# A change to a kernel

A Trainium2 kernel in raw Bass. Each change is traced through the code before it is run; then its result is given, and at the end why.

## The inputs

From the reference program:

~~~python
D_MODEL = 1024
BATCH = 1
SEQ = 2048
DEPTH = 1
PL_DIM = 256
MIX_WIDTH = D_MODEL
DIFF_WIDTH = MIX_WIDTH // 2
RWKV_WIDTH = MIX_WIDTH - DIFF_WIDTH
DIFF_HEAD_DIM = 64
DIFF_HEADS = DIFF_WIDTH // (2 * DIFF_HEAD_DIM)
RWKV_HEAD = 64
RWKV_HEADS = RWKV_WIDTH // RWKV_HEAD
D_DECAY_LORA = 64
D_AAA_LORA = 64
D_GATE_LORA = 160
IN_COLS = 3 * DIFF_WIDTH + 3 * RWKV_WIDTH
ROPE_THETA = 10000.0
Q_BLOCK = 128
NORM_EPS = 1e-6
SUBLN_EPS = 1e-5
GN_EPS = 64e-5
N_GROUPS = 4
EXPERTS_PER_GROUP = 8
N_EXPERTS = N_GROUPS * EXPERTS_PER_GROUP
TOP_K = 2
D_EXPERT = 512
MOE_BLOCK = 128
MAX_POS_OFFSET = 1024
kernel_name = "hymba_diffattn_rwkv7_hmoe_block"
~~~

The reference program's inputs, by name, type and shape:

~~~text
x: float32 [1, 2048, 1024]
p: float32 [1, 1, 2048, 256]
positions: int32 [1, 2048]
attn_norm_g: float32 [1, 1024]
w_in: float32 [1, 1024, 3072]
q_norm_g: float32 [1, 64]
k_norm_g: float32 [1, 64]
lambda_q1: float32 [1, 64]
lambda_k1: float32 [1, 64]
lambda_q2: float32 [1, 64]
lambda_k2: float32 [1, 64]
diff_out_g: float32 [1, 128]
mu_rkv: float32 [1, 3, 512]
mu_wag: float32 [1, 3, 1024]
w0: float32 [1, 512]
w_lora_a: float32 [1, 1024, 64]
w_lora_b: float32 [1, 64, 512]
a0: float32 [1, 512]
a_lora_a: float32 [1, 1024, 64]
a_lora_b: float32 [1, 64, 512]
g_lora_a: float32 [1, 1024, 160]
g_lora_b: float32 [1, 160, 512]
k_k: float32 [1, 512]
k_a: float32 [1, 512]
r_k: float32 [1, 8, 64]
gn_w: float32 [1, 512]
gn_b: float32 [1, 512]
w_out: float32 [1, 1024, 1024]
moe_norm_g: float32 [1, 1024]
w_group: float32 [1, 1024, 4]
w_expert_router: float32 [1, 4, 1024, 8]
w_gate: float32 [1, 32, 1024, 512]
w_up: float32 [1, 32, 1024, 512]
w_down: float32 [1, 32, 512, 1024]
w_pl: float32 [1, 256, 1024]
pl_norm_g: float32 [1, 1024]
pl_gate_norm_g: float32 [1, 1024]
w_pl_gate: float32 [1, 1024, 1024]
~~~

## The kernel

This version passes the check below. Parts that the changes do not touch are left out, as marked.

~~~python
import math
from contextlib import ExitStack, nullcontext
import numpy as np
import concourse.bass as bass
from concourse import mybir
F32 = mybir.dt.float32
I32 = mybir.dt.int32
BF16 = mybir.dt.bfloat16
U32 = mybir.dt.uint32
ALU = mybir.AluOpType
ACT = mybir.ActivationFunctionType
AX = mybir.AxisListType
P = 128
SEQ, D = 2048, 1024
TILES = SEQ // P
KD = D // P
# ... lines 17 to 25 left out
BANK = 512
# ... lines 27 to 33 left out
def phase_project(nc, t, ident):
    KP = KD // W_PIECES
    order = []
# ... lines 37 to 49 left out
    BANKS = 4
# ... lines 51 to 59 left out
    with ExitStack() as ctx:
        sb = lambda n, s, d=F32: ctx.enter_context(nc.sbuf_tensor(n, s, d))
        sems = []
        def sem(name):
            sems.append(t["semctx"].enter_context(nc.semaphore(name)))
            return sems[-1]
        ps = lambda n, s: ctx.enter_context(nc.psum_tensor(n, s, F32))
        w2 = [[sb(f"w_in_part{s}{k}", [P, KD, BANK]) for k in range(2)] for s in range(3)]
# ... lines 68 to 70 left out
        gain = sb("attn_gain", [P, D])
        hT = [sb(f"hnT{s}", [P, KD, P + 1]) for s in range(2)]
# ... lines 73 to 93 left out
        pT = ps("p_hT", [P, 2, BANK]); pZ = ps("p_z", [P, BANKS, BANK]); pL = ps("p_l1", [P, BANK]); pLT = ps("p_l1T", [P, BANK])
        x_in = [sem(f"A_x_in{s}") for s in range(2)]
        w_raw = [sem(f"A_w_raw{n}") for n in range(W_PIECES)]
        w_high = sem("A_w_high"); w_low = sem("A_w_low")
# ... lines 98 to 102 left out
        hT_psum = sem("A_hT_psum"); hTa = sem("A_hT_lo"); hTd = sem("A_hT_hi"); h_high = sem("A_h_high"); h_low = sem("A_h_low")
# ... lines 104 to 120 left out
        def landing(n):
            room = (qsq, by_cos, by_sin, qkT) if n < 3 * W_PIECES else (x_sb[0], x_sb[1], hT[0], hT[1])
            room = room[n % W_PIECES][:]
            flat = room if len(room.shape) == 2 else room.rearrange("p a b -> p (a b)")
# ... lines 125 to 259 left out
        def _(act):
            def split(n):
# ... lines 262 to 350 left out
        def _(dve):
            def split(n):
                c, k = piece(n)
                dve.wait_ge(w_high, n + 1)
                part = lambda b: w_part(c, b)[:, k, :].bitcast(F32R)
# ... lines 356 to 366 left out
            def low(i):
                dve.wait_ge(h_high, i + 1)
                part = lambda k: hs[i % 3][:, k, :, :].bitcast(F32R)
# ... lines 370 to 463 left out
            def rotate(i):
# ... lines 465 to 473 left out
                flat = lambda x: x.rearrange("p g (h d) -> p (g h) d", h=2)
# ... lines 475 to 611 left out
def phase_attention(nc, t, ident, spent=()):
# ... lines 613 to 634 left out
    with ExitStack() as ctx:
        sb = lambda n, s, d=F32: ctx.enter_context(nc.sbuf_tensor(n, s, d))
        sem = lambda n: t["semctx"].enter_context(nc.semaphore(n))
        ps = lambda n, s: ctx.enter_context(nc.psum_tensor(n, s, F32))
# ... lines 639 to 664 left out
        def part(h, row):
# ... lines 666 to 715 left out
        def _(act):
# ... lines 717 to 745 left out
            def turned(n):
                for h, u in combined_beside(n):
                    copy_aT(h, u)
                    if u == 0 and h >= 1:
                        take_o(h - 1)
# ... lines 751 to 834 left out
        def _(pe):
# ... lines 836 to 868 left out
            def turn(g, u):
                n = UNIT0[g] + u
                pe.wait_ge(attn_done, n + 1)
                if n >= 1:
                    pe.wait_ge(Tc_done, n)
                for b in range(U[g][u] // P):
                    last = nc.tensor.transpose(pT[:, b * P:(b + 1) * P], prob[g % 2][0][:, u * BANK + b * P:u * BANK + (b + 1) * P], ident[:])
                last.then_inc(T_done, 1)
# ... lines 877 to 906 left out
        self.sem, self.at = sem, {n: k + 1 for k, n in enumerate(names)}
# ... lines 908 to 932 left out
BANKS = 6
# ... lines 934 to 943 left out
def phase_rwkv(nc, t, ident):
    with ExitStack() as ctx:
        sb = lambda n, s, d=F32: ctx.enter_context(nc.sbuf_tensor(n, s, d))
        sem = lambda n: t["semctx"].enter_context(nc.semaphore(n))
# ... lines 948 to 964 left out
        S = [two(f"c_S{k}", [P, 4, DH]) for k in range(2)]
# ... lines 966 to 969 left out
        ps = ctx.enter_context(nc.psum_tensor("p_ring", [P, 8, BANK], F32))
        z_in = [sem(f"C_z_in{k}") for k in range(2)]; g_in = [sem(f"C_g_in{k}") for k in range(2)]; par = sem("C_params"); o_out = sem("C_out")
        cs_p = sem("C_masks"); passed = sem("C_passed")
        PE = Events(sem("C_pe"), PE_JOBS); AC = Events(sem("C_act"), ACT_EV)
# ... lines 974 to 1341 left out
        def _(pe):
            pe.wait_ge(cs_p, 1)
            def step(i, s, what, j):
# ... lines 1345 to 1364 left out
                def job(name, make, *waits):
# ... lines 1366 to 1380 left out
                def each(name, hs, mm, *waits):
# ... lines 1382 to 1385 left out
                    job(name, make, *waits)
                def chunked(name, hs, mm, *waits):
# ... lines 1388 to 1392 left out
                    job(name, make, *waits)
                def cols(b, h, w):
                    return b[:, h * w:(h + 1) * w]
                def at(h):
# ... lines 1397 to 1489 left out
GROUPS, PER_GROUP = 4, 8
EXPERTS = GROUPS * PER_GROUP
DX = 512
KX = DX // P
BLOCKS = 2 * SEQ // P + EXPERTS
SLOTS = 3
DOWN_SLOTS = 2
# ... lines 1497 to 1500 left out
PL = 256
# ... lines 1502 to 1509 left out
def known(i):
    return i if isinstance(i, int) else None
# ... lines 1512 to 1515 left out
def load_matrix(sp, t, dst, name, e, landed):
    sp.dma_start(dst, t[name][bass.ds(e, 1)].rearrange("o (k p) n -> p (o k) n", p=P)).then_inc(landed, 16)
def split_high(nc, high, src):
    return nc.scalar.copy(high, src)
def split_low(nc, low, src, high):
    return nc.vector.tensor_tensor(low, src, high, ALU.subtract)
def matmul_split(nc, out, lhsT, rhs, steps, start=True, stop=True):
    for k in range(steps):
        for n, (a, b) in enumerate(PARTS):
            last = nc.tensor.matmul(out, lhsT(a, k), rhs(b, k), start=(start and k == 0 and n == 0),
                                    stop=(stop and k == steps - 1 and n == len(PARTS) - 1))
    return last
class Rsqrt:
    def __init__(self, pool, sb, name, steps_done):
# ... lines 1530 to 1532 left out
        for n, v in enumerate((1.0 / D, NORM_EPS, -0.5)):
            pool.memset(self.c[:, n:n + 1], v)
        pool.drain()
    def __call__(self, out, total, i, done):
        pool = self.pool
        if known(i) != 0:
            pool.wait_ge(done, i)
        pool.tensor_tensor(self.ms[:], total, self.c[:, 0:1], ALU.mult).then_inc(self.steps_done, 1)
        pool.wait_ge(self.steps_done, i * 2 + 1)
# ... lines 1542 to 1556 stand in the diff
        s_w = [sem(f"D_w_out{h}") for h in range(2)]; w_high = sem("D_w_high"); w_low = sem("D_w_low"); s_par = sem("D_params")
        mix_in = [sem(f"D_mix_in{s}") for s in range(2)]; x_in = [sem(f"D_x_in{s}") for s in range(2)]
        mT_psum = sem("D_mixT_psum"); mT_a = sem("D_mixT_lo"); mT_d = sem("D_mixT_hi"); out_done = sem("D_out")
        x1_half = [sem(f"D_x1_half{h}") for h in range(2)]; x1_done = sem("D_x1"); ss_done = sem("D_ss"); rstd_done = sem("D_rstd"); h2_done = sem("D_h2"); h2_out = [sem(f"D_h2_store{s}") for s in range(2)]; x1_out = [sem(f"D_x1_store{s}") for s in range(2)]; zeroed = sem("D_zeros"); z_out = sem("D_zero_blocks")
        hT_psum = sem("D_h2T_psum"); hT_a = sem("D_h2T_lo"); hT_d = sem("D_h2T_hi"); lg_psum = sem("D_logits_psum"); lg_sb = sem("D_logits")
        passed = sem("D_passed")
        block = ctx.enter_context(nc.Block())
        @block.sync
        def _(sp):
            def load_mix(i, s):
                sp.dma_start(mix[s][:], t["mix"][bass.ds(i * P, P), :]).then_inc(mix_in[s], 16)
            def load_x(i, s):
                sp.dma_start(x[s][:], t["x"][bass.ds(i * P, P), :]).then_inc(x_in[s], 16)
# ... lines 1570 to 1576 left out
            sp.dma_start(gain[:], t["moe_norm_g"].partition_broadcast(P)).then_inc(s_par, 16)
            with nc.allow_non_contiguous_dma(reason="144 KB of router weights, once"):
                sp.dma_start(wr[:, :, 0:GROUPS], t["w_group"].rearrange("(k p) g -> p k g", p=P)).then_inc(s_par, 16)
                for g in range(GROUPS):
                    a = GROUPS + g * PER_GROUP
                    sp.dma_start(wr[:, :, a:a + PER_GROUP], t["w_expert_router"][g].rearrange("(k p) e -> p k e", p=P)).then_inc(s_par, 16)
            def step(i, s):
                more = known(i) is None or i < TILES - 2
# ... lines 1585 to 1587 left out
                sp.dma_start(t["y"][bass.ds(i * 2 * P + BLOCKS // 2 * P, 2 * P), :].rearrange("(b p) n -> p b n", p=P),
                             zeros[:].unsqueeze(1).broadcast_to([P, 2, D])).then_inc(z_out, 16)
                sp.wait_ge(x1_done, i + 1)
                sp.dma_start(t["x1"][bass.ds(i * P, P), :], x1[s][:]).then_inc(x1_out[s], 16)
                if more:
# ... lines 1593 to 1598 stand in the diff
            for s in range(2):
                sp.wait_ge(h2_out[s], 8 * TILES)
# ... lines 1601 to 1611 left out
        def _(act):
            def copy_mT(i, s):
                act.wait_ge(mT_psum, i + 1)
                split_high(nc, mixT[s][0][:].rearrange("p (a k) n -> p a (k n)", a=2), p_mT[:]).then_inc(mT_a, 1)
            def copy_hT(i):
                act.wait_ge(hT_psum, i + 1)
                nc.scalar.copy(h2T[:, 0:4, :], p_hT[:, 0, :].rearrange("p (k n) -> p k n", k=4)).then_inc(hT_a, 1)
            copy_mT(0, 0)
            for h in range(2):
                half = slice(h * BANK, (h + 1) * BANK)
                act.wait_ge(s_w[h], 16)
                split_high(nc, w2[0][:, :, half], w_sb[:, :, half]).then_inc(w_high, 1)
            def step(i, s):
# ... lines 1625 to 1628 left out
                act.wait_ge(x1_done, i + 1)
                if known(i) is None or i >= 2:
# ... lines 1631 to 1636 stand in the diff
        def _(dve):
            def copy_mT(i, s):
                dve.wait_ge(mT_a, i + 1)
                flat = lambda k: mixT[s][k][:].rearrange("p (a k) n -> p a (k n)", a=2)
                split_low(nc, flat(1), p_mT[:], flat(0)).then_inc(mT_d, 1)
            def copy_hT(i):
                dve.wait_ge(hT_psum, i + 1)
                nc.vector.tensor_copy(h2T[:, 4:8, :], p_hT[:, 1, :].rearrange("p (k n) -> p k n", k=4)).then_inc(hT_d, 1)
            def copy_logits(i):
                dve.wait_ge(lg_psum, i + 1)
                nc.vector.tensor_copy(logits[:, bass.ds(i, 1), :], p_l[:, 0:GROUPS + EXPERTS].unsqueeze(1)).then_inc(lg_sb, 1)
            copy_mT(0, 0)
            for h in range(2):
                half = slice(h * BANK, (h + 1) * BANK)
                dve.wait_ge(w_high, h + 1)
                split_low(nc, w2[1][:, :, half], w_sb[:, :, half], w2[0][:, :, half]).then_inc(w_low, 1)
            def step(i, s):
# ... lines 1654 to 1658 left out
                if known(i) is None or i >= 2:
                    dve.wait_ge(x1_out[s], 8 * (i - s))
                for h in range(2):
                    dve.wait_ge(out_done, i * 2 + (h + 1))
                    half = slice(h * BANK, (h + 1) * BANK)
                    nc.vector.tensor_tensor(x1[s][:, half], p_o[:, h, :], x[s][:, half], ALU.add).then_inc(x1_half[h], 1)
# ... lines 1665 to 1667 left out
                    copy_logits(i - 1)
                dve.wait_ge(rstd_done, i + 1)
# ... lines 1670 to 1675 stand in the diff
        @block.tensor
        def _(pe):
            def mix_transposes(i, s):
                pe.wait_ge(mT_d, i)
                pe.wait_ge(mix_in[s], 8 * (i + 2 - s))
                for k in range(KD):
                    last = nc.tensor.transpose(p_mT[:, k // 4, (k % 4) * P:(k % 4 + 1) * P], mix[s][:, k * P:(k + 1) * P], ident[:])
                last.then_inc(mT_psum, 1)
            def h2_transposes(i, s):
                pe.wait_ge(h2_done, i + 1)
                for k in range(KD):
                    last = nc.tensor.transpose(p_hT[:, k // 4, (k % 4) * P:(k % 4 + 1) * P], h2[s][:, k * P:(k + 1) * P], ident[:])
                last.then_inc(hT_psum, 1)
            def route(i):
                if known(i) == 0:
                    pe.wait_ge(s_par, 16 * (2 + GROUPS))
                pe.wait_ge(hT_a, i + 1)
                pe.wait_ge(hT_d, i + 1)
# ... lines 1694 to 1698 left out
            def step(i, s):
                pe.wait_ge(mT_a, i + 1)
                pe.wait_ge(mT_d, i + 1)
                for h in range(2):
                    if known(i) != 0:
                        pe.wait_ge(x1_half[h], i)
                    pe.wait_ge(w_low, h + 1)
                    matmul_split(nc, p_o[:, h, :], lambda part, k: mixT[s][part][:, k, :],
                                 lambda part, k: w2[part][:, k, h * BANK:(h + 1) * BANK], KD).then_inc(out_done, 1)
# ... lines 1708 to 1711 left out
                if known(i) != 0:
                    route(i - 1)
# ... lines 1714 to 1720 stand in the diff
        E = EXPERTS
        g8 = sb("r_group_logits", [P, TILES, 8]); gmax = sb("r_group_max", [P, TILES, 8]); gidx = sb("r_group_idx", [P, TILES, 8], U32)
        gsel = sb("r_group", [P, TILES]); goh = sb("r_group_onehot", [P, TILES, GROUPS]); goff = sb("r_group_off", [P, TILES, GROUPS])
        iota_i = sb("r_iota_i", [P, P], I32); iota = sb("r_iota", [P, P])
        gex = sb("r_group_exp", [P, TILES, GROUPS]); gsum = sb("r_group_sum", [P, TILES])
        em = sb("r_masked", [P, TILES, E]); emax = sb("r_top", [P, TILES, 8]); eidx = sb("r_top_idx", [P, TILES, 8], U32)
        esel = sb("r_experts", [P, TILES, 2]); diff = sb("r_diff", [P, TILES]); den = sb("r_den", [P, TILES])
        oh = [sb(f"r_onehot{k}", [P, TILES, E]) for k in range(2)]; both = sb("r_both", [P, TILES, E])
        before = sb("r_before", [P, P]); ones = sb("r_ones", [P, P])
# ... lines 1730 to 1734 left out
        scratch = wgu[:, gu_slot(PRELOADED)].rearrange("p a k n -> p (a k n)").rearrange("p (k n) -> p k n", n=D)
        row_oh = scratch[:, 0:4, :].rearrange("p k n -> p (k n)").rearrange("p (a r) -> p a r", r=P)
        block_tok = scratch[:, 4:6, :].rearrange("p k n -> p (k n)").rearrange("p (a b) -> p a b", b=BLOCKS)
        past = scratch[0:1, 6:8, :].rearrange("p k n -> p (k n)").rearrange("p (b e) -> p b e", e=E); be = sb("r_block_expert", [1, BLOCKS]); be_i = sb("r_block_expert_i", [1, BLOCKS], I32)
        used = sb("r_used", [1, E]); bend1 = sb("r_bend1", [1, E]); turn = sb("r_turn", [1, E])
        order_f = sb("r_order_f", [1, E]); ends_f = sb("r_ends_f", [1, E])
# ... lines 1741 to 1746 stand in the diff
        @block.sync
        def _(sp):
            for landed in gu_in + dn_in:
                sp.sem_inc(landed, 16)
            for e in range(PRELOADED):
                s = gu_slot(e)
                load_matrix(sp, t, wgu[:, s, 0], "w_gate", e, gu_in[s])
                load_matrix(sp, t, wgu[:, s, 1], "w_up", e, gu_in[s])
                load_matrix(sp, t, wd[:, e], "w_down", e, dn_in[e])
        @block.gpsimd
        def _(pool):
            pool.iota(iota_i[:], [[1, P]], base=0, channel_multiplier=0)
            pool.iota(tok_i[:], [[P, TILES]], base=0, channel_multiplier=1)
            pool.memset(ids[:, BLOCKS:BLOCKS + 1], 0)
            pool.memset(ones[:], 1.0)
            pool.memset(before[:], 1.0)
            pool.drain()
            pool.affine_select(out=before[:], in_=before[:], compare_op=ALU.is_gt, fill=0.0, base=0,
# ... lines 1765 to 1788 stand in the diff
            tt = lambda o, a, b, op: v.tensor_tensor(o, a, b, op)
            v.memset(g8[:], LOW)
            dve.wait_ge(s_c, 1)
            dve.drain()
            v.tensor_copy(g8[:, :, 0:GROUPS], logits[:, :, 0:GROUPS])
# ... lines 1794 to 1801 left out
            s4 = [P, TILES, GROUPS]
            tt(gex[:], logits[:, :, 0:GROUPS], gmax[:, :, 0:1].broadcast_to(s4), ALU.subtract).then_inc(s_gm, 1)
# ... lines 1804 to 1814 left out
            for g in range(GROUPS):
                part = em[:, :, g * PER_GROUP:(g + 1) * PER_GROUP]
# ... lines 1817 to 1823 left out
            tt(diff[:].unsqueeze(2), emax[:, :, 1:2], emax[:, :, 0:1], ALU.subtract).then_inc(s_d, 1)
# ... lines 1825 to 1834 left out
            dve.wait_ge(s_de, 1)
# ... lines 1836 to 1885 left out
            for k in range(2):
                part = block_tok[:, k * TILES:(k + 1) * TILES, :]
# ... lines 1888 to 1953 left out
def phase_experts(nc, t, ident, ids, tab, ends, order, wgu, wd, gu_in, dn_in, w_plg, fin):
    with ExitStack() as ctx:
        sb = lambda n, s, d=F32: ctx.enter_context(nc.sbuf_tensor(n, s, d))
        sem = lambda n: t["semctx"].enter_context(nc.semaphore(n))
# ... lines 1958 to 1960 left out
        ps = lambda n, s: ctx.enter_context(nc.psum_tensor(n, s, F32))
        p_xT = ps("pe_xT", [P, 2, BANK]); p_g = ps("pe_gate", [P, BANK]); p_u = ps("pe_up", [P, BANK])
        p_hT = ps("pe_hT", [P, BANK]); p_y = ps("pe_y", [P, 2, BANK])
# ... lines 1964 to 1966 left out
        silu_done = sem("E_silu"); h_done = sem("E_h"); hT_psum = sem("E_hT_psum"); hT_high = sem("E_hT_high"); hT_low = sem("E_hT_low")
# ... lines 1968 to 2014 left out
        def _(pool):
            def gather(i):
# ... lines 2017 to 2019 left out
                pool.tensor_copy(idx[:], ids[:, bass.ds(i, 1)]).then_inc(idx_ready, 1)
                pool.wait_ge(idx_ready, i + 1)
                pool.sem_inc(passed, 1)
                pool.indirect_dma_start(x[:], None, t["h2"], bass.IndirectOffsetOnAxis(ap=idx[:], axis=0)).then_inc(x_in, 16)
# ... lines 2024 to 2042 left out
        def _(act):
            def copy_xT(i):
# ... lines 2045 to 2047 left out
                split_high(nc, xT[0][:].rearrange("p (a k) n -> p a (k n)", a=2), p_xT[:]).then_inc(xT_high, 1)
            def copy_hT(i):
                act.wait_ge(hT_psum, i + 1)
                if known(i) != 0:
                    act.wait_ge(dn_used, i * 4)
                split_high(nc, hT[0][:].rearrange("p k n -> p (k n)"), p_hT[:]).then_inc(hT_high, 1)
# ... lines 2054 to 2057 left out
            def gate(i, slot):
                act.wait_ge(gu_ready, i + 1)
                for g in range(4):
# ... lines 2061 to 2064 left out
                    split_high(nc, ring[0][:, g, :], gate_grain(slot, g)).then_inc(gu_high, 1)
            def up(i, slot):
                for g in range(4):
                    act.wait_ge(gu_used, i * 8 + (g + 1))
                    split_high(nc, ring[0][:, g, :], gate_grain(slot, 4 + g)).then_inc(gu_high, 1)
            def down(i, slot, before, between=None):
                act.wait_ge(dn_ready, i + 1)
                for g in range(4):
                    before(g)
                    split_high(nc, ring[0][:, g, :], down_grain(slot, g)).then_inc(dn_high, 1)
                    if g == 0 and between:
                        between()
            def copy_y(i):
# ... lines 2078 to 2080 left out
                nc.scalar.copy(y[:].rearrange("p (a n) -> p a n", a=2), p_y[:]).then_inc(y_done, 1)
            def store_y(i):
                act.wait_ge(y_done, i + 1)
                act.dma_start(t["y"][bass.ds(i * P, P), :], y[:]).then_inc(y_out, 16)
            held = [gate_slot(0), None]
            def body(i):
# ... lines 2087 to 2091 left out
                nc.scalar.activation(sg[:], p_g[:], ACT.Silu).then_inc(silu_done, 1)
# ... lines 2093 to 2113 left out
        def _(dve):
            def copy_xT(i):
                dve.wait_ge(xT_high, i + 1)
                flat = lambda k: xT[k][:].rearrange("p (a k) n -> p a (k n)", a=2)
                split_low(nc, flat(1), p_xT[:], flat(0)).then_inc(xT_low, 1)
            def copy_hT(i):
                dve.wait_ge(hT_high, i + 1)
                flat = lambda k: hT[k][:].rearrange("p k n -> p (k n)")
                split_low(nc, flat(1), p_hT[:], flat(0)).then_inc(hT_low, 1)
            slots = {}
            def gate_up(i, first):
# ... lines 2125 to 2127 left out
                for g in range(first, first + 4):
                    dve.wait_ge(gu_high, i * 8 + (g + 1))
                    split_low(nc, ring[1][:, g % 4, :], gate_grain(slot, g), ring[0][:, g % 4, :]).then_inc(gu_low, 1)
            def down(i):
                slot = dve.value_load(tab[0:1, 1 + SLOTS, bass.ds(i, 1)], min_val=0, max_val=DOWN_SLOTS - 1)
                for g in range(4):
                    dve.wait_ge(dn_high, i * 4 + (g + 1))
                    split_low(nc, ring[1][:, g, :], down_grain(slot, g), ring[0][:, g, :]).then_inc(dn_low, 1)
            def body(i):
# ... lines 2137 to 2141 left out
                if known(i) != 0:
                    dve.wait_ge(hT_psum, i)
# ... lines 2144 to 2155 left out
        def _(pe):
# ... lines 2157 to 2163 left out
            def h_transposes(i):
# ... lines 2165 to 2169 left out
                last.then_inc(hT_psum, 1)
# ... lines 2171 to 2184 left out
            def down(i):
# ... lines 2186 to 2188 left out
                for g in range(4):
                    pe.wait_ge(dn_low, i * 4 + (g + 2))
                    for half in range(2):
                        for a, b in PARTS:
                            first, final = g == 0 and (a, b) == PARTS[0], g == 3 and (a, b) == PARTS[-1]
                            last = nc.tensor.matmul(p_y[:, half, :], hT[a][:, g, :], ring[b][:, g, half * BANK:(half + 1) * BANK], start=first, stop=final)
# ... lines 2195 to 2205 left out
            x_transposes(0)
            steps(pe, body, tail)
# ... lines 2208 to 2244 stand in the diff
            load_x1(1, 1)
# ... lines 2246 to 2255 stand in the diff
            for s in range(2):
                sp.wait_ge(stored[s], 16 * (TILES // 2))
        @block.gpsimd
        def _(pool):
            rsqrt = Rsqrt(pool, sb, "f_rsqrt", sem("F_rsqrt"))
            rsqrt_pl = Rsqrt(pool, sb, "f_rsqrt_pl", sem("F_rsqrt_pl"))
            def gather(i, s):
                if known(i) is None or i >= 2:
                    pool.wait_ge(x2_done, i - 1)
                pool.sem_inc(passed, 1)
                for k in range(2):
                    pool.tensor_copy(idx[s][k][:], dest[:, k, bass.ds(i, 1)]).then_inc(idx_ready, 1)
                pool.wait_ge(idx_ready, i * 2 + 2)
                pool.sem_inc(passed, 1)
                for k in range(2):
                    pool.indirect_dma_start(y[s][k][:], None, t["y"], bass.IndirectOffsetOnAxis(ap=idx[s][k][:], axis=0)).then_inc(y_in[s], 16)
# ... lines 2272 to 2275 left out
            def norm_pl(i, s):
                pool.wait_ge(pss_done, i + 1)
# ... lines 2278 to 2295 left out
        def _(act):
            def square(i, s):
                act.wait_ge(ss_done, i)
                act.wait_ge(x2_done, i + 1)
                nc.scalar.activation(junk[:], x2[s][:], ACT.Square, accum_out=ss[:, s:s + 1]).then_inc(ss_done, 1)
# ... lines 2301 to 2318 stand in the diff
            square_pl(0, 0)
            square(0, 0)
            copy_hT(0)
            def step(i, s):
                if known(i) != TILES - 1:
                    square(i + 1, 1 - s)
                act.wait_ge(g_psum, i + 1)
                act.wait_ge(out_done, i)
# ... lines 2327 to 2334 stand in the diff
        def _(dve):
            def combine(i, s):
                dve.wait_ge(y_in[s], 16 * (i + 2 - s))
                dve.wait_ge(x1_in[s], 8 * (i + 2 - s))
                if known(i) is None or i >= 2:
                    dve.wait_ge(out_done, i - 1)
                nc.vector.scalar_tensor_tensor(x2[s][:], y[s][0][:], wts[:, bass.ds(i, 1), 0], x1[s][:], ALU.mult, ALU.add)
                dve.drain()
                nc.vector.scalar_tensor_tensor(x2[s][:], y[s][1][:], wts[:, bass.ds(i, 1), 1], x2[s][:], ALU.mult, ALU.add).then_inc(x2_done, 1)
            def make_hg(i, s):
                dve.wait_ge(rstd_done, i + 1)
                dve.wait_ge(hT_psum, i)
                dve.wait_ge(x2_done, i + 1)
                nc.vector.scalar_tensor_tensor(hg[:], x2[s][:], rstd[:, s:s + 1], g_gain[:], ALU.mult, ALU.mult).then_inc(hg_done, 1)
            def copy_hT(i):
# ... lines 2350 to 2363 stand in the diff
                nc.vector.tensor_tensor(pl[s][:], pl[s][:], gate[:], ALU.mult)
                dve.drain()
# ... lines 2366 to 2378 stand in the diff
            make_hg(0, 0)
            copy_hT(0)
            dve.wait_ge(s_par[1], 16)
            def step(i, s):
# ... lines 2383 to 2385 left out
                    combine(i + 1, 1 - s)
                norm_pl(i, s)
# ... lines 2388 to 2395 stand in the diff
        def _(pe):
            def hg_transposes(i):
                pe.wait_ge(hg_done, i + 1)
# ... lines 2399 to 2435 stand in the diff
        sb = lambda n, s, d=F32: ctx.enter_context(nc.sbuf_tensor(n, s, d))
        dram = lambda n, s, d=F32: nc.dram_tensor(n, s, d).ap()
        t = {name: ap[0] for name, ap in a.items()}
        t["p"] = t["p"][0]
# ... lines 2440 to 2446 stand in the diff
            t["semctx"] = early
            spent = phase_project(nc, t, ident)
            t["semctx"] = ctx
            phase_attention(nc, t, ident, spent)
        phase_rwkv(nc, t, ident)
        wts = sb("expert_weights", [P, TILES, 2]); dest = sb("expert_rows", [P, 2, TILES], U32)
        ids = sb("row_tokens", [P, BLOCKS + 1], U32); tab = sb("block_table", [1, 2 + SLOTS + DOWN_SLOTS, BLOCKS + 2], I32); ends = sb("turn_ends", [1, 3 * EXPERTS + 2], I32)
        order = sb("turn_experts", [1, EXPERTS], I32)
        gu_in = [ctx.enter_context(nc.semaphore(f"E_gate_up_in{s}")) for s in range(SLOTS)]
        dn_in = [ctx.enter_context(nc.semaphore(f"E_down_in{s}")) for s in range(DOWN_SLOTS)]
# ... lines 2457 to 2468 stand in the diff
INPUTS = ["x", "p", "positions", "attn_norm_g", "w_in", "q_norm_g", "k_norm_g", "lambda_q1", "lambda_k1", "lambda_q2", "lambda_k2",
          "diff_out_g", "mu_rkv", "mu_wag", "w0", "w_lora_a", "w_lora_b", "a0", "a_lora_a", "a_lora_b", "g_lora_a", "g_lora_b",
          "k_k", "k_a", "r_k", "gn_w", "gn_b", "w_out", "moe_norm_g", "w_group", "w_expert_router", "w_gate", "w_up", "w_down",
          "w_pl", "pl_norm_g", "pl_gate_norm_g", "w_pl_gate"]
# ... lines 2473 to 2486 left out
~~~

## The check

Each version is built for the chip and then run in the instruction-level simulator with its race detector on. The run must end, and the outputs must be finite and agree with the reference within bounds. A version can fail by a data race, a semaphore race, a deadlock, NaN or inf, wrong values, a read of memory that it has not written, or a refusal by the build. The simulator fills memory that was never written with NaN and refuses most reads of bytes that still belong to an earlier tile.

## Change 1, to the kernel above

~~~diff
--- before.py
+++ after.py
@@ -1542,15 +1542,16 @@
         pool.tensor_tensor(self.ms[:], self.ms[:], self.c[:, 1:2], ALU.add).then_inc(self.steps_done, 1)
         pool.wait_ge(self.steps_done, i * 2 + 2)
         pool.tensor_tensor(out, self.ms[:], self.c[:, 2:3], ALU.pow).then_inc(done, 1)
-def phase_out(nc, t, ident, logits):
+def phase_out(nc, t, ident, logits, emb):
     with ExitStack() as ctx:
         sb = lambda n, s, d=F32: ctx.enter_context(nc.sbuf_tensor(n, s, d))
         sem = lambda n: t["semctx"].enter_context(nc.semaphore(n))
-        w_sb = sb("d_w_out", [P, KD, D]); w2 = [sb(f"d_w_out_part{k}", [P, KD, D], F32R) for k in range(2)]; wr = sb("d_w_router", [P, KD, GROUPS + EXPERTS]); gain = sb("d_gain", [P, D])
+        w_sb = nc.alloc_sbuf_tensor_at("d_w_out", [P, KD, D], F32, offset=emb["at"]); w2 = [sb(f"d_w_out_part{k}", [P, KD, D], F32R) for k in range(2)]; wr = sb("d_w_router", [P, KD, GROUPS + EXPERTS]); gain = sb("d_gain", [P, D])
         mix = [sb(f"d_mix{s}", [P, D]) for s in range(2)]; x = [sb(f"d_x{s}", [P, D]) for s in range(2)]
         mixT = [[sb(f"d_mixT{s}{k}", [P, KD, P], F32R) for k in range(2)] for s in range(2)]
         h2T = sb("d_h2T", [P, KD, P])
         h2 = [sb(f"d_h2{s}", [P, D]) for s in range(2)]; x1 = [sb(f"d_x1{s}", [P, D]) for s in range(2)]
+        w_pl = sb("d_w_pl", [P, PL // P, D])
         zeros = sb("d_zeros", [P, D]); ss = sb("d_ss", [P, 2]); rstd = sb("d_rstd", [P, 2])
         ps = lambda n, s: ctx.enter_context(nc.psum_tensor(n, s, F32))
         p_mT = ps("pd_mixT", [P, 2, BANK]); p_o = ps("pd_out", [P, 2, BANK]); p_hT = ps("pd_h2T", [P, 2, BANK]); p_l = ps("pd_logits", [P, BANK])
@@ -1593,6 +1594,10 @@
                     load_x(i + 2, s)
                 sp.wait_ge(h2_done, i + 1)
                 sp.dma_start(t["h2"][bass.ds(i * P, P), :], h2[s][:]).then_inc(h2_out[s], 16)
+                if known(i) == 1:
+                    sp.wait_ge(w_low, 2)
+                    sp.dma_start(w_pl[:], t["w_pl"].rearrange("(k p) n -> p k n", p=P)).then_inc(emb["in"], 16)
+                    sp.dma_start(emb["p"][:], t["p"].rearrange("(t p) n -> p t n", p=P)).then_inc(emb["in"], 16)
             sp.wait_ge(zeroed, 1)
             first_pairs_last(sp, TILES, step)
             sp.wait_ge(z_out, 16 * TILES)
@@ -1631,6 +1636,9 @@
                     act.wait_ge(h2_out[s], 8 * (i - s))
                     act.wait_ge(hT_psum, i - 1)
                 nc.scalar.activation(h2[s][:], x1[s][:], ACT.Square, accum_out=ss[:, s:s + 1]).then_inc(ss_done, 1)
+                if known(i) == TILES - 2:
+                    act.wait_ge(emb["in"], 32)
+                    split_high(nc, emb["w"][0][:], w_pl[:]).then_inc(emb["act"], 1)
             first_pairs_last(act, TILES, step)
             copy_hT(TILES - 1)
         @block.vector
@@ -1670,6 +1678,9 @@
                 if known(i) == 0:
                     dve.wait_ge(s_par, 16 * (2 + GROUPS))
                 nc.vector.scalar_tensor_tensor(h2[s][:], x1[s][:], rstd[:, s:s + 1], gain[:], ALU.mult, ALU.mult).then_inc(h2_done, 1)
+                if known(i) == TILES - 2:
+                    dve.wait_ge(emb["act"], 1)
+                    split_low(nc, emb["w"][1][:], w_pl[:], emb["w"][0][:]).then_inc(emb["low"], 1)
             first_pairs_last(dve, TILES, step)
             copy_hT(TILES - 1)
             copy_logits(TILES - 1)
@@ -1714,7 +1725,13 @@
             first_pairs_last(pe, TILES, step)
             h2_transposes(TILES - 1, (TILES - 1) % 2)
             route(TILES - 1)
-def phase_route(nc, t, logits, wts, dest, ids, tab, ends, order, wgu, wd, gu_in, dn_in):
+PL_JOBS = [("turn", 0), ("turn", 1)] + [job for i in range(TILES - 2) for job in (("embed", i), ("turn", i + 2))] + [("embed", TILES - 2), ("embed", TILES - 1)]
+PL_TURNED = [PL_JOBS.index(("turn", i)) + 1 for i in range(TILES)]
+PL_DONE = [PL_JOBS.index(("embed", i)) + 1 for i in range(TILES)]
+PL_COPIES = [("split", 0), ("split", 1)] + [job for i in range(TILES - 2) for job in (("copy", i), ("split", i + 2))] + [("copy", TILES - 2), ("copy", TILES - 1)]
+PL_SPLIT = [PL_COPIES.index(("split", i)) + 2 for i in range(TILES)]
+PL_COPIED = [PL_COPIES.index(("copy", i)) + 2 for i in range(TILES)]
+def phase_route(nc, t, logits, wts, dest, ids, tab, ends, order, wgu, wd, gu_in, dn_in, emb, ident):
     with ExitStack() as ctx:
         sb = lambda n, s, d=F32: ctx.enter_context(nc.sbuf_tensor(n, s, d))
         sem = lambda n: t["semctx"].enter_context(nc.semaphore(n))
@@ -1741,6 +1758,9 @@
         hit = scratch[0:1, 6, :].rearrange("p (r e) -> p r e", e=E); looked = scratch[0:1, 7, :].rearrange("p (r e) -> p r e", e=E)
         ps_i = ctx.enter_context(nc.psum_tensor("pr_ids", [P, BANK], F32))
         ps_r = ctx.enter_context(nc.psum_tensor("pr_rank", [P, BANK], F32)); ps_t = ctx.enter_context(nc.psum_tensor("pr_total", [P, BANK], F32))
+        pT = [[sb(f"r_pT{s}{k}", [P, PL // P, P], F32R) for k in range(2)] for s in range(2)]
+        pT_raw = [sb(f"r_pT_raw{s}", [P, PL]) for s in range(2)]; pl_st = [sb(f"r_pl{s}", [P, D]) for s in range(2)]
+        p_pT = ctx.enter_context(nc.psum_tensor("pr_pT", [P, 2, PL], F32)); p_pl = ctx.enter_context(nc.psum_tensor("pr_pl", [P, 2, 2, BANK], F32))
         s_c = sem("R_consts"); s_gm = sem("R_group_max"); s_ge = sem("R_group_exp"); s_d = sem("R_diff"); s_de = sem("R_diff_exp")
         s_oh = sem("R_onehots"); s_rk = sem("R_ranks"); s_ohs = sem("R_row_onehots"); s_ids = sem("R_ids")
         block = ctx.enter_context(nc.Block())
@@ -1765,24 +1785,84 @@
                                pattern=[[1, P]], channel_multiplier=-1)
             pool.drain()
             pool.sem_inc(s_c, 1)
+            for i in range(TILES):
+                s = i % 2
+                flat = lambda k: pT[s][k][:].rearrange("p k n -> p (k n)")
+                pool.wait_ge(emb["act"], PL_SPLIT[i])
+                if i >= 2:
+                    pool.wait_ge(emb["pe"], PL_DONE[i - 2])
+                pool.tensor_tensor(flat(1), pT_raw[s][:], flat(0), ALU.subtract).then_inc(emb["low"], 1)
         @block.scalar
         def _(act):
+            def turned(i):
+                s = i % 2
+                act.wait_ge(emb["pe"], PL_TURNED[i])
+                if i >= 2:
+                    act.wait_ge(emb["pe"], PL_DONE[i - 2])
+                split_high(nc, pT[s][0][:].rearrange("p k n -> p (k n)"), p_pT[:, s, :])
+                if i >= 2:
+                    act.wait_ge(emb["low"], i)
+                nc.scalar.copy(pT_raw[s][:], p_pT[:, s, :]).then_inc(emb["act"], 1)
+            def stored(i):
+                s = i % 2
+                act.wait_ge(emb["pe"], PL_DONE[i])
+                if i >= 2:
+                    act.wait_ge(emb["out"][s], 16 * (i // 2))
+                nc.scalar.copy(pl_st[s][:].rearrange("p (h n) -> p h n", h=2), p_pl[:, s]).then_inc(emb["act"], 1)
+                act.wait_ge(emb["act"], PL_COPIED[i])
+                act.dma_start(t["pl"][i * P:(i + 1) * P, :], pl_st[s][:]).then_inc(emb["out"][s], 16)
+            turned(0)
+            turned(1)
             act.wait_ge(s_gm, 1)
             nc.scalar.activation(gex[:], gex[:], ACT.Exp).then_inc(s_ge, 1)
-            act.wait_ge(s_d, 1)
-            nc.scalar.activation(diff[:], diff[:], ACT.Exp).then_inc(s_de, 1)
+            for i in range(TILES):
+                stored(i)
+                if i + 2 < TILES:
+                    turned(i + 2)
+                if i == 0:
+                    act.wait_ge(s_d, 1)
+                    nc.scalar.activation(diff[:], diff[:], ACT.Exp).then_inc(s_de, 1)
+            for s in range(2):
+                act.wait_ge(emb["out"][s], 16 * (TILES // 2))
         @block.tensor
         def _(pe):
+            def turn(i):
+                s = i % 2
+                pe.wait_ge(emb["in"], 32)
+                if i >= 1:
+                    pe.wait_ge(emb["act"], PL_SPLIT[i - 1])
+                for k in range(PL // P):
+                    last = nc.tensor.transpose(p_pT[:, s, k * P:(k + 1) * P], emb["p"][:, i, k * P:(k + 1) * P], ident[:])
+                last.then_inc(emb["pe"], 1)
+            def embed(i):
+                s = i % 2
+                pe.wait_ge(emb["low"], i + 2)
+                if i >= 2:
+                    pe.wait_ge(emb["act"], PL_COPIED[i - 2])
+                for h in range(2):
+                    last = matmul_split(nc, p_pl[:, s, h, :], lambda part, k: pT[s][part][:, k, :],
+                                        lambda part, k: emb["w"][part][:, k, h * BANK:(h + 1) * BANK], PL // P)
+                last.then_inc(emb["pe"], 1)
+            def tiles(a, b):
+                for i in range(a, b):
+                    embed(i)
+                    if i + 2 < TILES:
+                        turn(i + 2)
+            turn(0)
+            turn(1)
+            tiles(0, 4)
             pe.wait_ge(s_c, 1)
             pe.wait_ge(s_oh, 1)
             flat = both[:].rearrange("p t e -> p (t e)")
             nc.tensor.matmul(ps_t[:], ones[:], flat, start=True, stop=True)
             nc.tensor.matmul(ps_r[:], before[:], flat, start=True, stop=True).then_inc(s_rk, 1)
+            tiles(4, 11)
             for a in range(2 * TILES):
                 if a % 8 == 0:
                     pe.wait_ge(s_ohs, a // 8 + 1)
                 last = nc.tensor.matmul(ps_i[:, 0:BLOCKS], row_oh[:, a, :], block_tok[:, a, :], start=(a == 0), stop=(a == 2 * TILES - 1))
             last.then_inc(s_ids, 1)
+            tiles(11, TILES)
         @block.vector
         def _(dve):
             v = nc.vector
@@ -2208,37 +2288,36 @@
 def final_inputs(nc, t):
     sb = lambda n, s: t["semctx"].enter_context(nc.sbuf_tensor(n, s, F32, side="right"))
     sem = lambda n: t["semctx"].enter_context(nc.semaphore(n))
-    return {"p": [sb(f"f_p{s}", [P, PL]) for s in range(2)], "x1": sb("f_x10", [P, D]), "w": sb("f_w_pl", [P, PL // P, D]),
-            "p_in": [sem(f"F_p_in{s}") for s in range(2)], "x1_in": sem("F_x1_in0"), "w_in": sem("F_w_pl")}
+    return {"pl": [sb(f"f_pl_raw{s}", [P, D]) for s in range(2)], "x1": sb("f_x10", [P, D]),
+            "pl_in": [sem(f"F_pl_in{s}") for s in range(2)], "x1_in": sem("F_x1_in0")}
 def final_loads(sp, t, fin):
     for s in range(2):
-        sp.dma_start(fin["p"][s][:], t["p"][s * P:(s + 1) * P, :]).then_inc(fin["p_in"][s], 16)
-    sp.dma_start(fin["w"][:], t["w_pl"].rearrange("(k p) n -> p k n", p=P)).then_inc(fin["w_in"], 16)
+        sp.dma_start(fin["pl"][s][:], t["pl"][s * P:(s + 1) * P, :]).then_inc(fin["pl_in"][s], 16)
     sp.dma_start(fin["x1"][:], t["x1"][0:P, :]).then_inc(fin["x1_in"], 16)
 def phase_final(nc, t, ident, wq, wts, dest, fin):
     with ExitStack() as ctx:
         sb = lambda n, s, d=F32: ctx.enter_context(nc.sbuf_tensor(n, s, d))
         sem = lambda n: t["semctx"].enter_context(nc.semaphore(n))
-        wp = fin["w"]; g_gain = sb("f_gate_gain", [P, D]); p_gain = sb("f_pl_gain", [P, D])
+        g_gain = sb("f_gate_gain", [P, D]); p_gain = sb("f_pl_gain", [P, D])
         idx = [[sb(f"f_idx{s}{k}", [P, 1], U32) for k in range(2)] for s in range(2)]
         y = [[sb(f"f_y{s}{k}", [P, D]) for k in range(2)] for s in range(2)]
-        pe_in = fin["p"]; pT = [[sb(f"f_pT{s}{k}", [P, PL // P, P], F32R) for k in range(2)] for s in range(2)]
+        raw_pl = fin["pl"]
         x1 = [fin["x1"], sb("f_x11", [P, D])]; x2 = [sb(f"f_x2{s}", [P, D]) for s in range(2)]; hg = sb("f_hg", [P, D]); hgT = [sb(f"f_hgT{k}", [P, KD, P], F32R) for k in range(2)]
-        wq2 = [sb(f"f_w_gate{k}", [P, KD, D], F32R) for k in range(2)]; wp2 = [sb(f"f_w_pl{k}", [P, PL // P, D], F32R) for k in range(2)]
+        wq2 = [sb(f"f_w_gate{k}", [P, KD, D], F32R) for k in range(2)]
         junk = sb("f_junk", [P, D]); junk2 = sb("f_junk2", [P, D], mybir.dt.bfloat16); gate = sb("f_gate", [P, D]); pl = [sb(f"f_pl{s}", [P, D]) for s in range(2)]; out = [sb(f"f_out{s}", [P, D]) for s in range(2)]
         ss = sb("f_ss", [P, 2]); rstd = sb("f_rstd", [P, 2]); pss = sb("f_pl_ss", [P, 2]); prstd = sb("f_pl_rstd", [P, 2])
         ps = lambda n, s: ctx.enter_context(nc.psum_tensor(n, s, F32))
-        p_hT = ps("pf_hgT", [P, 2, BANK]); p_g = ps("pf_gate", [P, 2, BANK]); p_pT = ps("pf_pT", [P, BANK]); p_pl = ps("pf_pl", [P, 2, BANK])
-        x1_in = [fin["x1_in"], sem("F_x1_in1")]; s_wp = fin["w_in"]; s_par = [sem(f"F_gain{k}") for k in range(2)]; p_in = fin["p_in"]
+        p_hT = ps("pf_hgT", [P, 2, BANK]); p_g = ps("pf_gate", [P, 2, BANK])
+        x1_in = [fin["x1_in"], sem("F_x1_in1")]; s_par = [sem(f"F_gain{k}") for k in range(2)]; pl_in = fin["pl_in"]
         y_in = [sem(f"F_y_in{s}") for s in range(2)]; part = sem("F_x2_part"); x2_done = sem("F_x2"); ss_done = sem("F_ss"); rstd_done = sem("F_rstd"); hg_done = sem("F_hg")
-        hT_psum = sem("F_hgT_psum"); hT_a = sem("F_hgT_lo"); hT_d = sem("F_hgT_hi"); pT_psum = sem("F_pT_psum"); pT_a = sem("F_pT_high"); pT_sb = sem("F_pT_low"); w_high = sem("F_w_high"); w_low = sem("F_w_low")
-        g_psum = sem("F_gate_psum"); gate_done = sem("F_gate"); pl_psum = sem("F_pl_psum"); pss_done = sem("F_pl_ss"); prstd_done = sem("F_pl_rstd")
+        hT_psum = sem("F_hgT_psum"); hT_a = sem("F_hgT_lo"); hT_d = sem("F_hgT_hi"); w_high = sem("F_w_high"); w_low = sem("F_w_low")
+        g_psum = sem("F_gate_psum"); gate_done = sem("F_gate"); pss_done = sem("F_pl_ss"); prstd_done = sem("F_pl_rstd")
         pl_read = sem("F_pl_read"); out_done = sem("F_out_ready"); stored = [sem(f"F_store{s}") for s in range(2)]; idx_ready = sem("F_idx"); passed = sem("F_passed")
         block = ctx.enter_context(nc.Block())
         @block.sync
         def _(sp):
-            def load_p(i, s):
-                sp.dma_start(pe_in[s][:], t["p"][bass.ds(i * P, P), :]).then_inc(p_in[s], 16)
+            def load_pl(i, s):
+                sp.dma_start(raw_pl[s][:], t["pl"][bass.ds(i * P, P), :]).then_inc(pl_in[s], 16)
             def load_x1(i, s):
                 sp.dma_start(x1[s][:], t["x1"][bass.ds(i * P, P), :]).then_inc(x1_in[s], 16)
             sp.dma_start(g_gain[:], t["pl_gate_norm_g"].partition_broadcast(P)).then_inc(s_par[0], 16)
@@ -2246,10 +2325,10 @@
             sp.dma_start(p_gain[:], t["pl_norm_g"].partition_broadcast(P)).then_inc(s_par[1], 16)
             def step(i, s):
                 if known(i) is None or i < TILES - 2:
-                    sp.wait_ge(pT_psum, i + 1)
-                    load_p(i + 2, s)
                     sp.wait_ge(x2_done, i + 1)
                     load_x1(i + 2, s)
+                    sp.wait_ge(pl_read, i + 1)
+                    load_pl(i + 2, s)
                 sp.wait_ge(out_done, i + 1)
                 sp.dma_start(t["out"][bass.ds(i * P, P), :], out[s][:]).then_inc(stored[s], 16)
             first_pairs_last(sp, TILES, step)
@@ -2301,18 +2380,11 @@
             def copy_hT(i):
                 act.wait_ge(hT_psum, i + 1)
                 split_high(nc, hgT[0][:].rearrange("p (a k) n -> p a (k n)", a=2), p_hT[:]).then_inc(hT_a, 1)
-            def copy_pT(i, s):
-                act.wait_ge(pT_psum, i + 1)
-                split_high(nc, pT[s][0][:].rearrange("p k n -> p (k n)"), p_pT[:, 0:PL]).then_inc(pT_a, 1)
             def square_pl(i, s):
-                act.wait_ge(pl_psum, i + 1)
+                act.wait_ge(pl_in[s], 8 * (i + 2 - s))
                 act.wait_ge(pss_done, i)
-                nc.scalar.activation(junk2[:].rearrange("p (a n) -> p a n", a=2), p_pl[:], ACT.Square,
+                nc.scalar.activation(junk2[:], raw_pl[s][:], ACT.Square,
                                      accum_out=pss[:, s:s + 1]).then_inc(pss_done, 1)
-            copy_pT(0, 0)
-            copy_pT(1, 1)
-            act.wait_ge(s_wp, 16)
-            split_high(nc, wp2[0][:], wp[:]).then_inc(w_high, 1)
             for h in range(2):
                 half = slice(h * BANK, (h + 1) * BANK)
                 split_high(nc, wq2[0][:, :, half], wq[:, h]).then_inc(w_high, 1)
@@ -2327,8 +2399,6 @@
                 nc.scalar.activation(gate[:].rearrange("p (a n) -> p a n", a=2), p_g[:], ACT.Sigmoid).then_inc(gate_done, 1)
                 if known(i) != TILES - 1:
                     copy_hT(i + 1)
-                    if known(i) is None or i < TILES - 2:
-                        copy_pT(i + 2, s)
                     square_pl(i + 1, 1 - s)
             first_pairs_last(act, TILES, step)
         @block.vector
@@ -2350,14 +2420,9 @@
                 dve.wait_ge(hT_a, i + 1)
                 flat = lambda k: hgT[k][:].rearrange("p (a k) n -> p a (k n)", a=2)
                 split_low(nc, flat(1), p_hT[:], flat(0)).then_inc(hT_d, 1)
-            def copy_pT(i, s):
-                dve.wait_ge(pT_a, i + 1)
-                flat = lambda k: pT[s][k][:].rearrange("p k n -> p (k n)")
-                split_low(nc, flat(1), p_pT[:, 0:PL], flat(0)).then_inc(pT_sb, 1)
             def norm_pl(i, s):
                 dve.wait_ge(prstd_done, i + 1)
-                nc.vector.scalar_tensor_tensor(pl[s][:].rearrange("p (a n) -> p a n", a=2), p_pl[:], prstd[:, s:s + 1],
-                                               p_gain[:].rearrange("p (a n) -> p a n", a=2), ALU.mult, ALU.mult).then_inc(pl_read, 1)
+                nc.vector.scalar_tensor_tensor(pl[s][:], raw_pl[s][:], prstd[:, s:s + 1], p_gain[:], ALU.mult, ALU.mult).then_inc(pl_read, 1)
             def finish(i, s):
                 dve.wait_ge(gate_done, i + 1)
                 dve.wait_ge(pl_read, i + 1)
@@ -2366,13 +2431,9 @@
                 if known(i) is None or i >= 2:
                     dve.wait_ge(stored[s], 8 * (i - s))
                 nc.vector.tensor_tensor(out[s][:], pl[s][:], x2[s][:], ALU.add).then_inc(out_done, 1)
-            copy_pT(0, 0)
-            copy_pT(1, 1)
-            dve.wait_ge(w_high, 1)
-            split_low(nc, wp2[1][:], wp[:], wp2[0][:]).then_inc(w_low, 1)
             for h in range(2):
                 half = slice(h * BANK, (h + 1) * BANK)
-                dve.wait_ge(w_high, h + 2)
+                dve.wait_ge(w_high, h + 1)
                 split_low(nc, wq2[1][:, :, half], wq[:, h], wq2[0][:, :, half]).then_inc(w_low, 1)
             combine(0, 0)
             dve.wait_ge(s_par[0], 16)
@@ -2388,8 +2449,6 @@
                 if known(i) != TILES - 1:
                     make_hg(i + 1, 1 - s)
                     copy_hT(i + 1)
-                    if known(i) is None or i < TILES - 2:
-                        copy_pT(i + 2, s)
             first_pairs_last(dve, TILES, step)
             finish(TILES - 1, 1)
         @block.tensor
@@ -2399,37 +2458,17 @@
                 for k in range(KD):
                     last = nc.tensor.transpose(p_hT[:, k // 4, (k % 4) * P:(k % 4 + 1) * P], hg[:, k * P:(k + 1) * P], ident[:])
                 last.then_inc(hT_psum, 1)
-            def p_transposes(i, s):
-                pe.wait_ge(p_in[s], 8 * (i + 2 - s))
-                pe.wait_ge(pT_sb, i)
-                for k in range(PL // P):
-                    last = nc.tensor.transpose(p_pT[:, k * P:(k + 1) * P], pe_in[s][:, k * P:(k + 1) * P], ident[:])
-                last.then_inc(pT_psum, 1)
-            def embed(i, s):
-                pe.wait_ge(pT_sb, i + 1)
-                pe.wait_ge(pl_read, i)
-                for h in range(2):
-                    last = matmul_split(nc, p_pl[:, h, :], lambda part, k: pT[s][part][:, k, :],
-                                        lambda part, k: wp2[part][:, k, h * BANK:(h + 1) * BANK], PL // P)
-                last.then_inc(pl_psum, 1)
-            p_transposes(0, 0)
-            p_transposes(1, 1)
-            pe.wait_ge(w_low, 1)
-            embed(0, 0)
             hg_transposes(0)
             def step(i, s):
                 pe.wait_ge(hT_d, i + 1)
                 pe.wait_ge(gate_done, i)
                 for h in range(2):
-                    pe.wait_ge(w_low, h + 2)
+                    pe.wait_ge(w_low, h + 1)
                     last = matmul_split(nc, p_g[:, h, :], lambda part, k: hgT[part][:, k, :],
                                         lambda part, k: wq2[part][:, k, h * BANK:(h + 1) * BANK], KD)
                 last.then_inc(g_psum, 1)
                 if known(i) != TILES - 1:
                     hg_transposes(i + 1)
-                    if known(i) is None or i < TILES - 2:
-                        p_transposes(i + 2, s)
-                    embed(i + 1, 1 - s)
             first_pairs_last(pe, TILES, step)
 def block_kernel(nc, a):
     with ExitStack() as ctx:
@@ -2440,7 +2479,7 @@
         t["semctx"] = ctx
         t["v"] = dram("s_v", [SEQ, RW]); t["qT"] = dram("s_qT", [SEQ, RW]); t["kT"] = dram("s_kT", [SEQ, RW])
         t["zn"] = dram("s_zn", [SEQ, QKV]); t["zr"] = dram("s_zr", [SEQ + 1, QKV]); t["lo"] = dram("s_lora", [3, SEQ, RW]); t["mix"] = dram("s_mix", [SEQ, D])
-        t["hT"] = dram("s_hT", [SEQ, 2 * D]); t["x1"] = dram("s_x1", [SEQ, D]); t["h2"] = dram("s_h2", [SEQ, D]); t["y"] = dram("s_y", [BLOCKS * P, D]);
+        t["hT"] = dram("s_hT", [SEQ, 2 * D]); t["x1"] = dram("s_x1", [SEQ, D]); t["h2"] = dram("s_h2", [SEQ, D]); t["y"] = dram("s_y", [BLOCKS * P, D]); t["pl"] = dram("s_pl", [SEQ, D])
         ident = sb("ident", [P, P])
         phase_constants(nc, t, ident)
         with ExitStack() as early:
@@ -2457,12 +2496,17 @@
         slots_at = -(-nc.sbuf_base // 32) * 32
         w_plg = sb("w_pl_gate_sb", [P, 2, KD, BANK])
         with ExitStack() as moe:
-            with nc.sbuf_tensor("router_logits", [P, TILES, GROUPS + EXPERTS], F32, side="right") as logits:
-                phase_out(nc, t, ident, logits)
+            with nc.sbuf_tensor("router_logits", [P, TILES, GROUPS + EXPERTS], F32, side="right") as logits, ExitStack() as moe_r:
+                emb = {"w": [moe_r.enter_context(nc.sbuf_tensor(f"r_w_pl_part{k}", [P, PL // P, D], F32R, side="right")) for k in range(2)],
+                       "p": moe_r.enter_context(nc.sbuf_tensor("r_p", [P, TILES, PL], F32, side="right"))}
+                emb["at"] = nc.sbuf_top
+                emb["in"], emb["pe"], emb["act"], emb["low"] = (ctx.enter_context(nc.semaphore(f"R_pl_{n}")) for n in ("in", "pe", "act", "low"))
+                emb["out"] = [ctx.enter_context(nc.semaphore(f"R_pl_out{k}")) for k in range(2)]
+                phase_out(nc, t, ident, logits, emb)
                 moe.enter_context(nc.sbuf_tensor("w_gate_up_slots_1_2", [P, SLOTS - 1, 2, KD, DX], F32))
                 wgu = nc.alloc_sbuf_tensor_at("w_gate_up_sb", [P, SLOTS, 2, KD, DX], F32, offset=slots_at)
                 wd = moe.enter_context(nc.sbuf_tensor("w_down_sb", [P, DOWN_SLOTS, KX, D], F32))
-                phase_route(nc, t, logits, wts, dest, ids, tab, ends, order, wgu, wd, gu_in, dn_in)
+                phase_route(nc, t, logits, wts, dest, ids, tab, ends, order, wgu, wd, gu_in, dn_in, emb, ident)
             fin = final_inputs(nc, t)
             phase_experts(nc, t, ident, ids, tab, ends, order, wgu, wd, gu_in, dn_in, w_plg, fin)
         phase_final(nc, t, ident, w_plg, wts, dest, fin)
~~~

### Trace

1. Hunks in order.
- `phase_out`: `w_sb` moves to `emb["at"]`; `w_pl` (8192 B) is added; SP loads `w_pl` and `emb["p"]` at i=1; ACT and DVE split `w_pl` at i=14.
- Job tables `PL_*`.
- `phase_route`: `pT`, `pT_raw`, `pl_st`, `p_pT`, `p_pl`; new loops on Pool, ACT and PE.
- `final_inputs`/`final_loads`: `pl` replaces `p` and `w`.
- `phase_final`: transposes, embedding and `wp2` go; `raw_pl`, `pl_in`, `load_pl` arrive; `w_high`/`w_low` renumber.
- `block_kernel`: DRAM `s_pl`, right-side tensors, six semaphores.

2. Does `w_sb` cover foreign bytes? It is KD·D·4 = 32768 B. The right side holds `logits` (16·36·4 = 2304 B), then two parts of 8192 B, then `r_p` of 16·256·4 = 16384 B. `emb["at"] = nc.sbuf_top` is read after these, so `w_sb` spans exactly 16384 + 16384 B, ending where `logits` begins. This reads `sbuf_top` as the lower edge of the right stack, as its use beside `side="right"` suggests.

3. Overlay order. ACT and DVE read `w_sb` into `w2`; each DVE half waits `w_high`, h+1, and increments `w_low`. SP does `sp.wait_ge(w_low, 2)` before writing `emb["p"]`, after both readers. ACT writes part 0 after `emb["in"]` reaches 32, which SP's loads give only after that wait. DVE writes part 1 after its own reads and `emb["act"]` 1. Two DMAs share `emb["in"]`, but every wait is for the full 32. Closed.

4. Are i=1 and i=14 integers? `known(i) == 0` and the negative `i - 1` guarded for i<2 need a static first pair; `known(i) is None or i < TILES - 2` needs a static last pair. The helper's body is left out; this reading rests on those lines. ACT at 14 waits only for loads issued at 1, and DVE at 14 for ACT after its square, so no cycle.

5. Space in `phase_out`. `w2` 65536, `wr` 1152, `gain` 4096, `mix` 8192, `x` 8192, `mixT` 16384, `h2T` 4096, `h2` 8192, `x1` 8192, `w_pl` 8192, `zeros` 4096, `ss`/`rstd` padded 64: 136384. Outer: `w_plg` 32768, `ident` 512, tables 128+128+288+1856+416+128 = 2944. Right: 35072. Sum 207680 against 208·1024 = 212992, which the Trainium skill's SBUF page gives as roughly usable. About 5,100 B remain for `Rsqrt` and anything in unseen lines. The printed tensors fit.

6. Space in `phase_route`. `w_plg` 32 KiB, slots 64, `wd` 32, right 34.25, new left tensors 4+2+8 = 14, listed routing tensors about 15, outer about 3.5: near 195 KiB. Lines 1730–1734 are left out; about 13 KiB stays for them. No excess is shown.

7. PSUM in `phase_route`: `ps_i`, `ps_r`, `ps_t` take three banks, `p_pT` 2·256·4 = 2048 B one bank, `p_pl` four. Eight exactly.

8. PE counts. `PL_JOBS` is turn0, turn1, embed0, turn2, …, embed13, turn15, embed14, embed15. PE issues the same order across `tiles(0,4)`, `(4,11)`, `(11,16)`. TURNED = 1, 2, 4, 6…; DONE[0] = 3, DONE[1] = 5, DONE[15] = 32.

9. ACT counts. `emb["act"]` stands at 1 after `phase_out`. SPLIT[0] = 2, SPLIT[1] = 3, COPIED[0] = 4, SPLIT[2] = 5, COPIED[15] = 33. ACT runs turned(0), turned(1), stored(0), turned(2)…, one increment each. They match.

10. Bank conflict on `p_pT`, both slots in one bank? turn(1) waits SPLIT[0] = 2, which follows both ACT reads of slot 0; turn(8) waits SPLIT[7]. ACT's read of i waits TURNED[i]. PE and ACT never share the bank. For `p_pl`, embed(2) waits COPIED[0], ACT waits DONE[i], and the slots lie in different banks.

11. Reuse of `pT` and `pT_raw`. Pool's write of part 1 at i≥2 waits DONE[i-2]; ACT's part 0 does as well. ACT's `pT_raw` write at i=2 waits `emb["low"]` 2, i.e. one from `phase_out` plus Pool's tile 0. embed(i) waits i+2: tile 15 needs 17 = 1+16. Pool reads only SBUF, so the skill's ban on PSUM for GpSimd is respected; that is why `pT_raw` exists. `split_high` has no increment, but the following ACT copy has one, and the Trainium skill's TensorE page calls ACT strict FIFO with completion-time updates in the PSUM page; no ACT instruction reads it back.

12. Store. stored(2) waits `emb["out"][0]` 16, stored(14) waits 112; ACT waits its own COPIED count before `act.dma_start`, so the DMA sees finished bytes. The end waits 128 on both slots, so `t["pl"]` is complete before `final_loads`.

13. Deadlock in `phase_route`? Pool increments `s_c` before its loop. ACT does turned(0) and turned(1) from PE's first turns, then Exp. It then does stored(0) and turned(2), which need embed(0), Pool tile 0 and turn(2), all free of routing. Then `s_d`, whose DVE producer follows `s_gm`. PE in `tiles(0,4)` needs ACT past `s_d`, which needs nothing of PE's rank matmuls; `s_oh` and `s_ohs` come later. No cycle in printed lines.

14. `phase_final` removed waits. Formerly square_pl went through `pl_psum` and `pl_read`. Is `pss[:, s]` now overwritten before Pool reads it? At i=2 square_pl waits `pl_in[0]` 32; load 2 is issued after `pl_read` 1, which follows norm_pl(0), which follows `prstd_done` 1 and Pool's read. The same chain protects `prstd`, and at i=15 it demands `pl_read` 14. `raw_pl` is protected as well: norm_pl(i) follows the square of i.

15. Does SP's new wait close a cycle? At step i it needs norm_pl(i), which needs pl tile i, loaded at SP step i-2, and ACT's square_pl(i) at its step i-1. `load_x1` precedes the wait. finish(i-1) needs `gate_done` i, given before square_pl(i). Lines 2383–2385 are partly unseen, but nothing printed closes a loop. SP skips the loads at 14 and 15.

16. Weight counts: ACT now makes two `w_high` increments; DVE waits 1, 2; PE waits `w_low` 1, 2. `hgT` and `p_hT` reuse still runs through `g_psum`, `hT_a` and `hT_d`. `junk2` stays ordered by `pss_done`.

17. Names and semaphores. `w_pl` is written by DMA before the split; `emb["w"]` before embed across the blocks. Local `turn` only shadows a tensor within the PE function. Semaphores: six added, five removed (`F_w_pl`, `F_pT_psum`, `F_pT_high`, `F_pT_low`, `F_pl_psum`), net one more; the total cannot be formed from printed lines.

18. Weighing. No printed line yields a fault. The riskiest new access is the DMA into `emb["p"]` over `w_sb`, closed by `sp.wait_ge(w_low, 2)`; next is the shared `p_pT` bank, closed by `pe.wait_ge(emb["act"], PL_SPLIT[i - 1])`. Residual risk lies in SBUF space and the semaphore total. The forecast is a pass.

Verdict before the run: it passes the check (chance of passing: 82 in 100).

### Result

The version passed the check.

## Why change 1 passed

A near version failed with a data race:

~~~text
PsumBankConflict: PSUM bank conflict (core 0): Activation READ(pr_pT) and the earlier PE WRITE(pr_pT) both use PSUM bank 3, partitions 0-31, and nothing orders them: the earlier instruction is PE instruction #12484 and engine Activation is only synchronized with PE instructions through #12482.
Prior Instruction I-24938 :  PE Matmult out=[dt.float32@pr_pT_set+384:[[512, 128], [1, 128]]] in=[dt.float32@ident_set:[[128, 128], [1, 128]], dt.float32@r_p_set+384:[[4096, 128], [1, 128]]] start_tensor_calc=True stop_tensor_calc=True is_transpose=True tile_size=(128, 128) tile_position=(0, 0)  update:S[R_pl_pe]++1
[cut]
~~~

From that version to this one:

~~~diff
--- before.py
+++ after.py
@@ -1830,6 +1830,6 @@
                 s = i % 2
                 pe.wait_ge(emb["in"], 32)
-                if i >= 2:
-                    pe.wait_ge(emb["act"], PL_SPLIT[i - 2])
+                if i >= 1:
+                    pe.wait_ge(emb["act"], PL_SPLIT[i - 1])
                 for k in range(PL // P):
                     last = nc.tensor.transpose(p_pT[:, s, k * P:(k + 1) * P], emb["p"][:, i, k * P:(k + 1) * P], ident[:])
~~~

`p_pT` is `[P, 2, PL]` in F32: 2·256·4 = 2048 bytes, one PSUM bank for both slots. Alternating `s` therefore separates columns, not banks. The easiest break is PE transposing one tile while ACT still copies the previous one.

The present wait, `pe.wait_ge(emb["act"], PL_SPLIT[i - 1])` under `if i >= 1`, prevents it. turn(1) waits for 2. That value arrives with the `pT_raw` copy, the second of ACT's two reads of tile 0. In the other direction ACT waits `PL_TURNED[i]`, and the next turn needs that tile's split.

The near version waited `PL_SPLIT[i - 2]` only from i = 2, so turn(1) had no wait on ACT. Its message fits: the PE write at `pr_pT_set+384` from `r_p_set+384` is slot 1, tile 1, k = 1. Activation is synchronized only through #12482, two instructions before #12484, so #12482 is turn(0)'s last transpose. The read is likely turned(0)'s copy of slot 0; its address is cut off.

The message gives the checker's rule: one bank, same partitions, nothing orders them. The Trainium skill's PSUM page gives the chip's side, for two engines in one bank and quadrant at the same time, at disjoint columns too: an error and mostly wrong data for the reader. The near version on a chip: not run.

The trace in hindsight. The forecast was right. Step 10 decided it: it asked whether both slots share a bank and closed that with SPLIT[0] = 2, the very wait the near version lacks. Step 7's bank size supports it.



Step 2 rested on a reading of `sbuf_top`, step 4 on the unprinted `first_pairs_last`, and steps 5, 6, 13 and 15 partly on left-out lines. The pass shows that space, the semaphore total and wait order held in the build and simulator. It settles nothing about the chip.

To carry over. When a change double-buffers small tiles inside one PSUM tensor, work out whether the slots share a 2 KiB bank and a 32-partition quadrant; if they do, the write of one slot and the other engine's read of the other slot must be ordered, not only the same slot's reuse.
